# A change to a kernel

A Trainium2 kernel in Tile. Each change is traced through the code before it is run; then its result is given, and at the end why.

## The inputs

From the reference program:

~~~python
D_MODEL = 2048
BATCH = 1
SEQ = 256
DEPTH = 2
N_MIXERS = 2
N_RET_LAYERS = (DEPTH + 1) // 2
N_MLA_LAYERS = DEPTH // 2
RET_QK_DIM = 256
RET_HEADS = D_MODEL // RET_QK_DIM
RET_V_DIM = 2 * RET_QK_DIM
RET_QK = RET_HEADS * RET_QK_DIM
RET_VD = RET_HEADS * RET_V_DIM
RET_IN = 2 * RET_QK + 2 * RET_VD
RET_CHUNK = 128
MLA_NOPE = 128
MLA_ROPE = 64
MLA_V = 128
MLA_HEADS = D_MODEL // MLA_V
MLA_Q_LORA = D_MODEL // 4
MLA_KV_LORA = 512
MLA_IN = MLA_Q_LORA + MLA_KV_LORA + MLA_ROPE
MLA_Q_BLOCK = 128
D_FF = -(-8 * D_MODEL // (3 * 256)) * 256
ROPE_THETA = 10000.0
NORM_EPS = 1e-6
POS_OFFSET_MAX = 4096
kernel_name = "hybrid_retention_mla_swiglu_sandwich"
_drawn_inputs = setup_inputs
def setup_inputs(seed: int = 0) -> dict:
    key = jax.random.key(seed)
    ks = jax.random.split(key, 17)
    f32 = jnp.float32
    def w(k, shape, fan_in):
        return jax.random.normal(k, shape, f32) * (fan_in ** -0.5)
    def gain(k, shape):
        return 1.0 + 0.02 * jax.random.normal(k, shape, f32)
    x = jax.random.normal(ks[0], (BATCH, SEQ, D_MODEL), f32)
    positions = (jnp.arange(SEQ, dtype=jnp.int32)[None, :]
                 + jax.random.randint(ks[1], (BATCH, 1), 0, POS_OFFSET_MAX, dtype=jnp.int32))
    return {
        "x": x,
        "positions": positions,
        "norm_mix_pre": gain(ks[2], (DEPTH, D_MODEL)),
        "norm_mix_post": gain(ks[3], (DEPTH, D_MODEL)),
        "norm_ffn_pre": gain(ks[4], (DEPTH, D_MODEL)),
        "norm_ffn_post": gain(ks[5], (DEPTH, D_MODEL)),
        "ret_w_in": w(ks[6], (N_RET_LAYERS, D_MODEL, RET_IN), D_MODEL),
        "ret_gn_g": gain(ks[7], (N_RET_LAYERS, RET_VD)),
        "ret_w_out": w(ks[8], (N_RET_LAYERS, RET_VD, D_MODEL), RET_VD),
        "mla_w_in": w(ks[9], (N_MLA_LAYERS, D_MODEL, MLA_IN), D_MODEL),
        "mla_g_q": gain(ks[10], (N_MLA_LAYERS, MLA_Q_LORA)),
        "mla_g_kv": gain(ks[11], (N_MLA_LAYERS, MLA_KV_LORA)),
        "mla_w_uq": w(ks[12], (N_MLA_LAYERS, MLA_Q_LORA, MLA_HEADS * (MLA_NOPE + MLA_ROPE)), MLA_Q_LORA),
        "mla_w_ukv": w(ks[13], (N_MLA_LAYERS, MLA_KV_LORA, MLA_HEADS * (MLA_NOPE + MLA_V)), MLA_KV_LORA),
        "mla_w_out": w(ks[14], (N_MLA_LAYERS, MLA_HEADS * MLA_V, D_MODEL), MLA_HEADS * MLA_V),
        "ffn_w_gu": w(ks[15], (DEPTH, D_MODEL, 2 * D_FF), D_MODEL),
        "ffn_w_down": w(ks[16], (DEPTH, D_FF, D_MODEL), D_FF),
    }
def setup_inputs(seed=0):
    import zlib
    import numpy as np
    out = dict(_drawn_inputs(seed))
    spreads = {}
    factors = {'norm_ffn_post': 3.124, 'mla_g_q': 5.276, 'mla_g_kv': 3.812}
    for name, (base, spread) in spreads.items():
        noise = np.random.default_rng([zlib.crc32(name.encode()), seed]).standard_normal(out[name].shape)
        drawn = base * np.exp(spread * noise) if base else spread * noise
        out[name] = __import__('jax').numpy.asarray(drawn.astype(out[name].dtype))
    for name, factor in factors.items():
        out[name] = (out[name] * factor).astype(out[name].dtype)
    return out
~~~

## The kernel

This version passes the check below. Parts that the changes do not touch are left out, as marked.

~~~python
import math
from contextlib import ExitStack
import concourse.bass as bass
import concourse.tile as tile
from concourse import mybir
from concourse._compat import with_exitstack
F32 = mybir.dt.float32
F32R = mybir.dt.float32r
I32 = mybir.dt.int32
AF = mybir.ActivationFunctionType
ALU = mybir.AluOpType
PSUM = bass.MemoryType.PSUM
P = 128
SEQ = 256
D = 2048
DT = D // P
NT = SEQ // P
EPS = 1e-6
RH, RK, RV = 8, 256, 512
FF = 5632
AH, NOPE, ROPE, AV = 16, 128, 64, 128
QD = NOPE + ROPE
LORA = 512
NF_R, NF_M = RK // 2, ROPE // 2
# ... lines 25 to 34 stand in the diff
MAGIC = 1.5 * 2.0**23
def _split_two_pi():
    parts, rest = [], 2.0 * math.pi
    for _ in range(3):
        unit = 2.0 ** (math.floor(math.log2(rest)) - 11)
        part = math.floor(rest / unit) * unit
        parts.append(part)
        rest -= part
    return parts
@with_exitstack
def trunk(
# ... lines 46 to 51 left out
    g_mix_post: bass.AP,
    g_ffn_post: bass.AP,
    ret_qk: bass.AP,
    ret_vg: bass.AP,
# ... lines 56 to 59 left out
    mla_out: bass.AP,
    w_gu: bass.AP,
    w_down: bass.AP,
    out: bass.AP,
):
    nc = tc.nc
    nc.scalar.preload_act_table_set("silu_and_others")
    sb = ctx.enter_context(tc.tile_pool(name="sb", bufs=1))
# ... lines 68 to 72 left out
    junk = sb.tile([P, 512], mybir.dt.bfloat16, tag="junk", name="junk")
# ... lines 74 to 77 left out
        for _ in range(n):
            nc.tensor.matmul(warm, idle[:, 0:P], idle, start=True, stop=True)
    use(7)
    xs = sb.tile([P, NT, D], F32, tag="xs", name="xs")
# ... lines 82 to 92 left out
    def small(n, tag, bufs, name):
        return sb.tile([P, n], F32, tag=tag, bufs=bufs, name=name)
# ... lines 95 to 102 left out
    todo = []
# ... lines 104 to 116 left out
    def rotary_tables():
        with tc.tile_pool(name="rot", bufs=1) as rp:
# ... lines 119 to 125 left out
            def rounded(src, scale, name):
                a = rp.tile([P, NT, NF], F32, tag="rot", bufs=7, name=f"{name}_a")
                nc.vector.tensor_scalar(
                    a, src, scalar1=scale, scalar2=MAGIC, op0=ALU.mult, op1=ALU.add
# ... lines 130 to 135 left out
            kl = rp.tile([P, NT, NF], F32, tag="rot", bufs=7, name="kl")
            nc.vector.scalar_tensor_tensor(
                out=kl, in0=kh, scalar=-4096.0, in1=k, op0=ALU.mult, op1=ALU.add
            )
            r = ang
            for n, part in enumerate(_split_two_pi()):
                for m, (count, factor) in enumerate(((kh, 4096.0), (kl, 1.0))):
                    nxt = rp.tile([P, NT, NF], F32, tag="rot", bufs=7, name=f"r{n}{m}")
                    nc.vector.scalar_tensor_tensor(
                        out=nxt, in0=count, scalar=-part * factor, in1=r, op0=ALU.mult, op1=ALU.add
# ... lines 146 to 148 left out
            rc = rp.tile([P, NT, NF], F32, tag="rot", bufs=7, name="rc")
            nc.vector.tensor_scalar(rc, r, scalar1=lim, scalar2=-lim, op0=ALU.min, op1=ALU.max)
            ra = rp.tile([P, NT, NF], F32, tag="rot", bufs=7, name="ra")
            nc.vector.scalar_tensor_tensor(
                out=ra, in0=rc, scalar=-1.0, in1=rc, op0=ALU.mult, op1=ALU.max
            )
            rb = rp.tile([P, NT, NF], F32, tag="rot", bufs=7, name="rb")
            nc.vector.tensor_scalar(
                rb, ra, scalar1=-1.0, scalar2=math.pi / 2, op0=ALU.mult, op1=ALU.add
# ... lines 158 to 160 left out
    tp7 = ctx.enter_context(tc.tile_pool(name="tp7", bufs=1))
    wp = ctx.enter_context(tc.tile_pool(name="wp", bufs=1))
    RAW, WB = 4, 5
    def split(hi, lo, src, g=None):
        if g is None:
            nc.scalar.copy(out=hi, in_=src)
            nc.vector.tensor_sub(out=lo, in0=src, in1=hi.bitcast(F32))
        else:
            nc.scalar.activation(out=hi, in_=src, func=AF.Copy, scale=g)
            nc.vector.scalar_tensor_tensor(
                out=lo, in0=src, scalar=g, in1=hi.bitcast(F32), op0=ALU.mult, op1=ALU.subtract
            )
    def weights(load, parts, name):
        raw = wp.tile([P, 1024], F32, tag="raw", bufs=RAW, name=f"{name}_raw")
        load(raw)
        hi = wp.tile([P, 1024], F32R, tag="whi", bufs=WB, name=f"{name}_hi")
# ... lines 177 to 183 stand in the diff
        nc.vector.tensor_sub(out=sums[:, 0], in0=a10, in1=a11)
        nc.vector.tensor_sub(out=sums[:, 1], in0=sums[:, 0], in1=a00)
# ... lines 186 to 212 stand in the diff
            banks = [[mm_bank(f"{name}_b{t}{c}") for c in range(2)] for t in range(NT)]
        else:
            cols = banks[1]
            banks = banks[0]
# ... lines 217 to 219 left out
        def product(bank, a, b):
            for i, j in ((0, 0), (0, 1), (1, 0)):
                plan.append(("mm", bank, lambda a=a, i=i: a()[i], lambda b=b, j=j: b()[j]))
        def run(t, kt, cs):
            for i, j in ((0, 0), (0, 1), (1, 0)):
                for c in cs:
                    a, n = cols[c]
                    plan.append((
                        "mm", (t, c), lambda kt=kt, c=c, i=i: lhs(kt, t, c)[i],
                        lambda kt=kt, a=a, n=n, j=j: w[kt][j][:, a : a + n],
                    ))
        def runs(t, some, by_bank):
            if by_bank:
                for c in range(2):
                    for kt in some:
                        run(t, kt, (c,))
                    if t == 1 and c == 0 and between is not None:
                        plan.append(("do", lambda: between(banks)))
            else:
                for kt in some:
# ... lines 240 to 255 stand in the diff
                1: (1, lambda: lhs(k0, 0, 0), b(k0, 0)), 2: ((0, 0), lambda: lhs(k1, 0, 0), b(k1, 0)),
                3: ((0, 1), s[3], b(k1, 1)), 4: ((1, 0), lambda: lhs(k1, 1, 0), t[4]),
                5: (5, s[0], t[1]), 6: (6, s[1], t[2]), 7: (7, s[2], t[3]),
            }
            for i in (1, 6, 5, 7, 2, 3, 4) if final else (1, 2, 3, 5, 7, 6, 4):
                product(*m[i])
# ... lines 262 to 274 stand in the diff
            src = parts[t, c]
            nc.vector.tensor_tensor(out=banks[t][c], in0=banks[t][c], in1=src, op=ALU.add)
        def adds(t):
            for c in range(2):
                plan.append(("add", (t, c), lambda c=c: add(t, c)))
        sevens = sorted(sevens)
        after = 2 * sevens[-1] + 2 if sevens else kts
        held = [[], []]
        for kt in range(kts):
            plan.append(("do", lambda kt=kt: load_one(kt)))
            if kt // 2 in sevens:
                if kt % 2:
                    p = kt // 2
                    plan.append(("do", lambda p=p: sums(p)))
                    if p == sevens[0]:
                        plan.append(("do", m_banks))
                    seven(p, p == sevens[-1])
                    if p == sevens[-1]:
                        plan.append(("do", combine))
                continue
            for t in range(NT):
                held[t].append(kt)
            last = kt == kts - 1
            if last or kt < kts - tail:
                runs(0, held[0], last and tail > 1)
                held[0] = []
# ... lines 301 to 304 left out
            pairs = after <= kt < after + 4 and kt % 2 == after % 2
            if last or lead <= kt + 1 < kts - max(skew - 1, 0) and not pairs:
                runs(1, held[1], last and skew > 1)
                held[1] = []
        begun, closed, added = set(), set(), set()
        ends = {}
        for n, e in enumerate(plan):
            if e[0] == "add":
                added.add(e[1])
# ... lines 314 to 316 left out
        for n, e in enumerate(plan):
            if e[0] == "do":
                e[1]()
            elif e[0] == "add":
                e[2]()
                added.add(e[1])
            else:
                bank = e[1]
                out = banks[bank[0]][bank[1]][:, 0 : cols[bank[1]][1]] if isinstance(bank, tuple) else ms[bank]
                nc.tensor.matmul(
                    out, e[2](), e[3](), start=bank not in begun, stop=ends[bank, bank in added] == n,
                    skip_group_check=bank in added,
                )
# ... lines 330 to 360 stand in the diff
        for j in range(n):
# ... lines 362 to 375 stand in the diff
    def rms(ssq, n, tag, name):
        s = small(1, "s1", 4, f"{name}_s")
        nc.vector.tensor_reduce(out=s, in_=ssq, axis=mybir.AxisListType.X, op=ALU.add)
        v = small(1, "v1", 4, f"{name}_v")
# ... lines 380 to 387 stand in the diff
            make(t, i)
            norm_piece(t, i, ssq[t], col)
# ... lines 390 to 398 stand in the diff
        def parted(half, b):
            ah = wp.tile([P, 2, NT, P], F32R, tag="ah", bufs=3, name=f"{name}_ah")
            al = wp.tile([P, 2, NT, P], F32R, tag="al", bufs=3, name=f"{name}_al")
# ... lines 402 to 415 stand in the diff
            for c in range(4):
                sl = slice(c * 512, (c + 1) * 512)
                update(t, 4 * c, 4)
                nc.sync.dma_start(out=ov[:, t, sl], in_=xs[:, t, sl])
        if not last:
# ... lines 421 to 442 stand in the diff
                    squares(banks[t][c], ssq[t][:, col : col + 1])
                    if col == 2:
                        part = small(1, "s1", 4, f"{name}_s{t}")
                        nc.vector.tensor_reduce(
                            out=part, in_=ssq[t][:, 0:3], axis=mybir.AxisListType.X, op=ALU.add
                        )
                        rest = small(1, "v1", 4, f"{name}_v{t}")
                        nc.vector.tensor_scalar(
                            rest, part, scalar1=1.0 / D, scalar2=EPS, op0=ALU.mult, op1=ALU.add
                        )
                    if col == 3:
                        mean = small(1, "m1", 4, f"{name}_m{t}")
                        nc.vector.tensor_scalar(
                            mean, ssq[t][:, 3:4], scalar1=1.0 / D, scalar2=rest, op0=ALU.mult, op1=ALU.add
                        )
                        r[t] = rsqrt(mean, 1, "ry", 4, f"{name}_r{t}")
            def scaled(banks, t):
# ... lines 460 to 467 stand in the diff
                if last:
                    scaled(banks, 0)
                    finish(0)
                else:
                    piece(0, 0)
# ... lines 473 to 486 stand in the diff
        if last:
            finish(1)
        else:
            for k, t, i in NEXT:
                later(k, lambda t=t, i=i: piece(t, i))
    def retention():
        first = [small(len(PIECES), "nxt", 4, f"first{t}") for t in range(NT)]
        def load_x(c, t):
            nc.sync.dma_start(
                out=xs[:, t, c * 512 : (c + 1) * 512], in_=xv[:, t, c * 512 : (c + 1) * 512]
            )
        def load_constants():
            nc.sync.dma_start(out=pos_i, in_=pos)
# ... lines 500 to 511 stand in the diff
        later(0, lambda: use(3))
        nc.sync.dma_start(out=gcol, in_=gains)
        for k, c, t in ((1, 0, 1), (2, 1, 0), (3, 1, 1), (5, 2, 0), (6, 2, 1), (8, 3, 0), (9, 3, 1)):
            later(k, lambda c=c, t=t: load_x(c, t))
# ... lines 516 to 518 left out
            (7, 0, 3), (7, 1, 3), (10, 0, 4), (10, 1, 4),
        ):
            later(k, lambda t=t, i=i: norm_piece(t, i, first[t], G_MIX))
        def qk_group(gq):
# ... lines 523 to 534 stand in the diff
            def rotated(banks, rope_c, rope_s, rp):
                res = []
                for t in range(NT):
                    bc = rope_c[:, t, :][:, None, None, :].to_broadcast([P, 2, 2, NF_R])
                    bs = rope_s[:, t, :][:, None, None, :].to_broadcast([P, 2, 2, NF_R])
                    ab = []
                    for c in range(2):
                        v = banks[t][c].rearrange("p (h two f) -> p h two f", h=2, two=2)
                        a = rp.tile([P, 2, 2, NF_R], F32, tag="ra", bufs=2, name="rope_a")
                        b = rp.tile([P, 2, 2, NF_R], F32, tag="rb", bufs=2, name="rope_b")
                        nc.vector.tensor_tensor(out=a, in0=v, in1=bc, op=ALU.mult)
                        nc.vector.tensor_tensor(out=b, in0=v, in1=bs, op=ALU.mult)
                        ab.append((a, b))
                    for a, b in ab:
                        o = rp.tile([P, 2, 2, NF_R], F32, tag="ro", bufs=4, name="rope_o")
                        nc.vector.tensor_sub(out=o[:, :, 0, :], in0=a[:, :, 0, :], in1=b[:, :, 1, :])
                        nc.vector.tensor_add(out=o[:, :, 1, :], in0=b[:, :, 0, :], in1=a[:, :, 1, :])
                        res.append(o.rearrange("p h two f -> p (h two) f"))
                return res
            def head_scores(gq, rot, rp):
                dec = rp.tile([P, 2, 3 * P], F32, tag="dec", bufs=1, name=f"dec{gq}")
                nc.sync.dma_start(
                    out=dec,
                    in_=consts[:, C_DEC + gq * 6 * P : C_DEC + (gq + 1) * 6 * P].rearrange(
# ... lines 559 to 561 left out
                qkT = rp.tile([P, 2, 4, NT, P], F32, tag="qkT", bufs=1, name=f"qkT{gq}")
                def transposes(t, c):
                    tp = misc_bank(f"rtp{gq}{t}{c}")
                    for j in range(4):
                        nc.tensor.transpose(tp[:, j * P : (j + 1) * P], rot[2 * t + c][:, j, :], ident)
                    nc.scalar.copy(
                        out=qkT[:, c, :, t, :], in_=tp.rearrange("p (j q) -> p j q", j=4)
                    )
                def products(h2):
                    sc = misc_bank(f"rsc{gq}{h2}")
                    for kb, (a, n) in enumerate(((0, 2 * P), (2 * P, P))):
# ... lines 573 to 588 left out
            with tc.tile_pool(name="rt_q", bufs=1) as rp:
                rope_c = rp.tile([P, NT, NF_R], F32, name="rope_c")
                rope_s = rp.tile([P, NT, NF_R], F32, name="rope_s")
                for gq in range(4):
                    banks = qk_group(gq)
                    if gq == 0:
                        rx = [rms(first[t], D, "rx", f"first_r{t}") for t in range(NT)]
# ... lines 596 to 604 left out
            with tc.tile_pool(name="rt_v", bufs=1) as rp:
                yT = rp.tile([P, RH * 4, NT, P], F32, name="yT")
                def mixed(h, t, pr, v, sg):
# ... lines 608 to 613 left out
                    for n, (left, right) in enumerate(terms):
                        nc.tensor.matmul(y, left, right, start=n == 0, stop=n == len(terms) - 1)
                    st = rp.tile([P, 6], F32, tag="bst", bufs=4, name="bst")
                    nc.vector.bn_stats(out=st, in_=y)
                    mv = rp.tile([P, 2], F32, tag="bmv", bufs=4, name="bmv")
                    nc.vector.bn_aggr(out=mv, in_=st)
                    ve = rp.tile([P, 1], F32, tag="bve", bufs=4, name="bve")
                    nc.vector.tensor_scalar(ve, mv[:, 1:2], scalar1=EPS, scalar2=None, op0=ALU.add)
                    rs = rsqrt(ve, 1, "grs", 4, "grs")
                    z = rp.tile([P, RV], F32, tag="z", bufs=2, name="z")
                    nc.vector.scalar_tensor_tensor(
                        out=z, in0=y, scalar=mv[:, 0:1], in1=sg[:, t, :],
                        op0=ALU.subtract, op1=ALU.mult,
                    )
                    nc.vector.tensor_scalar(z, z, scalar1=rs, scalar2=None, op0=ALU.mult)
# ... lines 629 to 640 left out
                for h in range(RH):
                    if h:
                        banks = vg_group(h)
                    vh = rp.tile([P, NT, RV], F32R, tag="vh", bufs=1, name=f"vh{h}")
                    vl = rp.tile([P, NT, RV], F32R, tag="vl", bufs=1, name=f"vl{h}")
                    ph = rp.tile([P, 3 * P], F32R, tag="ph", bufs=1, name=f"ph{h}")
                    pl = rp.tile([P, 3 * P], F32R, tag="pl", bufs=1, name=f"pl{h}")
                    split(ph, pl, scores[h])
                    sg = rp.tile([P, NT, RV], F32, tag="sg", bufs=1, name=f"sg{h}")
                    for t in range(NT):
                        split(vh[:, t, :], vl[:, t, :], banks[t][0], rx[t])
                        nc.scalar.activation(
                            out=sg[:, t, :], in_=banks[t][1], func=AF.Silu, scale=rx[t]
                        )
                    for t in range(NT):
                        later(2 + t, lambda h=h, t=t, pr=(ph, pl), v=(vh, vl), sg=sg: mixed(h, t, pr, v, sg))
                def sums():
# ... lines 658 to 668 stand in the diff
        with tc.tile_pool(name=f"ff{i}", bufs=1) as fp:
            aT = fp.tile([P, FF // P, NT, P], F32, name=f"aT{i}")
            def transposes(j, t, a):
                tp = misc_bank(f"ftp{i}{j}{t}")
                for b in range(4):
                    nc.tensor.transpose(tp[:, b * P : (b + 1) * P], a[:, b * P : (b + 1) * P], ident)
                nc.scalar.copy(
# ... lines 676 to 682 stand in the diff
                else:
# ... lines 684 to 708 stand in the diff
            oT = mp.tile([P, AH, NT, P], F32, name="oT")
            c_hi = mp.tile([P, 8, NT, P], F32R, name="c_hi")
            c_lo = mp.tile([P, 8, NT, P], F32R, name="c_lo")
            krT = mp.tile([P, 2, NT, P], F32, name="krT")
            nc.vector.memset(krT, 0.0)
            scale = {}
            def rotate(pool, src, c, s, n, dst, name):
                bc = c[:, None, None, :].to_broadcast([P, n, 2, NF_M])
                bs = s[:, None, None, :].to_broadcast([P, n, 2, NF_M])
                a = pool.tile([P, n, 2, NF_M], F32, tag="ra", bufs=2, name=f"{name}a")
                b = pool.tile([P, n, 2, NF_M], F32, tag="rb", bufs=2, name=f"{name}b")
                nc.vector.tensor_tensor(out=a, in0=src, in1=bc, op=ALU.mult)
                nc.vector.tensor_tensor(out=b, in0=src, in1=bs, op=ALU.mult)
                nc.vector.tensor_sub(out=dst[:, :, 0, :], in0=a[:, :, 0, :], in1=b[:, :, 1, :])
                nc.vector.tensor_add(out=dst[:, :, 1, :], in0=b[:, :, 0, :], in1=a[:, :, 1, :])
            with tc.tile_pool(name="ml_c", bufs=1) as cp:
                kr_raw = cp.tile([P, DT, ROPE], F32, name="kr_raw")
                kr_w = cp.tile([P, DT, 2, ROPE], F32R, name="kr_w")
                krp = cp.tile([P, 2, NT, P], F32, name="krp")
                def kr_weights():
                    nc.sync.dma_start(out=kr_raw, in_=mla_kr)
                    for kt in range(DT):
                        split(
# ... lines 732 to 735 left out
                def kept(banks, t):
                    for c in range(2):
                        cv = cp.tile([P, LORA], F32, tag="cv", bufs=4, name=f"cv{t}{c}")
                        if c:
                            nc.vector.tensor_copy(out=cv, in_=banks[t][c])
                        else:
                            nc.scalar.copy(out=cv, in_=banks[t][c])
                        cs[t, c] = cv
                def latents(t, c):
# ... lines 745 to 749 left out
                    k4 = slice(4 * c, 4 * c + 4)
                    split(c_hi[:, k4, t, :], c_lo[:, k4, t, :], tp.rearrange("p (j q) -> p j q", j=4))
                def first_done(banks):
                    kept(banks, 0)
                    for c in range(2):
                        latents(0, c)
                banks = group(
                    h_lhs, DT, tile_load(mla_c, 0, "mc"), "mc", lead=4, skew=4, tail=2,
                    between=first_done,
                )
                kept(banks, 1)
                kr_bank = mm_bank("kr")
# ... lines 762 to 768 stand in the diff
                    later(2, lambda c=c: latents(1, c))
                for t in range(NT):
                    rx = rx_next[t]
                    sq = mp.tile([P, 2], F32, tag="csq", bufs=2, name=f"csq{t}")
# ... lines 773 to 775 left out
                    nc.vector.tensor_scalar(
                        r2, rx, scalar1=rx, scalar2=1.0 / LORA, op0=ALU.mult, op1=ALU.mult
                    )
                    v = mp.tile([P, 2], F32, tag="cvar", bufs=2, name="cvar")
                    nc.vector.tensor_scalar(v, sq, scalar1=r2, scalar2=EPS, op0=ALU.mult, op1=ALU.add)
                    rr = rsqrt(v, 2, "crs", 2, f"crs{t}")
                    s = mp.tile([P, 2], F32, tag="cscl", bufs=2, name=f"cscl{t}")
                    nc.vector.tensor_scalar(s, rr, scalar1=rx, scalar2=None, op0=ALU.mult)
                    sqs = mp.tile([P, 1], F32, tag="cqs", bufs=2, name=f"cqs{t}")
                    nc.vector.tensor_scalar(
                        sqs, s[:, 0:1], scalar1=QD**-0.5, scalar2=None, op0=ALU.mult
                    )
                    tabs = {}
                    for what, r in (("k", rx), ("q", sqs)):
                        for nm, src in (("c", cos_t), ("s", sin_t)):
                            tb = mp.tile([P, NF_M], F32, name=f"tab{what}{nm}{t}")
                            nc.vector.tensor_scalar(
                                tb, src[:, t, NF_R:NF], scalar1=r, scalar2=None, op0=ALU.mult
                            )
                            tabs[what + nm] = tb
                    scale[t] = sqs, s[:, 1:2], tabs
                def rotary_key():
                    tp = misc_bank("krtp")
                    for t in range(NT):
# ... lines 800 to 806 left out
                        rotate(
                            cp, kr[:, 0:ROPE].rearrange("p (n two f) -> p n two f", n=1, two=2),
                            tabs["kc"], tabs["ks"], 1, kr2[:, 0:1], "kr",
# ... lines 810 to 820 left out
                def pair_products(hp):
                    name = f"uq{hp}"
                    def load(kt):
                        def dma(raw):
                            nc.sync.dma_start(out=raw[:, 0 : 2 * QD + 512], in_=mla_up[hp, kt])
                        return weights(
                            dma, [(0, 2 * QD, gain(G_Q, kt)), (2 * QD, 512, gain(G_KV, kt))], f"{name}_w{kt}"
                        )
                    def lhs(kt, t, c):
                        return c_hi[:, c * 4 + kt, t, :], c_lo[:, c * 4 + kt, t, :]
                    qb = [[mm_bank(f"q{hp}{t}{c}") for c in range(2)] for t in range(NT)]
                    return group(
                        lhs, 4, load, name, lead=2 if hp else 4, banks=(qb, [(0, 2 * QD), (2 * QD, 512)])
                    )
                qb = pair_products(0)
            with tc.tile_pool(name="ml_a", bufs=1) as ap:
                def attention(hp, qb):
                    qkT = ap.tile([P, 4, NT, P], F32, tag="aqkT", bufs=1, name=f"aqkT{hp}")
# ... lines 839 to 867 left out
                    def rotary():
                        tp = misc_bank(f"artp{hp}")
# ... lines 870 to 874 left out
                        nc.scalar.copy(out=qrT, in_=tp[:, 0 : 2 * P].rearrange("p (t q) -> p t q", t=NT))
                    ps_ = {}
                    def scores(h):
                        sc = misc_bank(f"asc{hp}{h}")
# ... lines 879 to 886 left out
                        nc.vector.tensor_tensor(
                            out=sc[:, P : 3 * P], in0=sc[:, P : 3 * P], in1=mask, op=ALU.add
                        )
                        mx = ap.tile([P, 2], F32, tag="mx", bufs=4, name="mx")
                        sums = ap.tile([P, 2], F32, tag="sums", bufs=4, name="sums")
                        e = ap.tile([P, 3 * P], F32, tag="ex", bufs=2, name="ex")
                        for t, sl in ((1, slice(0, 2 * P)), (0, slice(2 * P, 3 * P))):
                            nc.vector.tensor_reduce(
                                out=mx[:, t : t + 1], in_=sc[:, sl], axis=mybir.AxisListType.X,
                                op=ALU.max, negate=True,
                            )
                            nc.scalar.activation(
                                out=e[:, sl], in_=sc[:, sl], func=AF.Exp, bias=mx[:, t : t + 1],
                                accum_out=sums[:, t : t + 1],
# ... lines 901 to 912 stand in the diff
                            nc.tensor.transpose(
                                tp[:, b * P : (b + 1) * P], ps_[h][:, a * P : (a + 1) * P], ident
                            )
                        pT = ap.tile([P, 3 * P], F32, tag="pT", bufs=2, name="pT")
                        nc.vector.tensor_copy(out=pT, in_=tp[:, 0 : 3 * P])
                        def values():
                            o = misc_bank(f"ao{hp}{h}")
# ... lines 920 to 925 left out
                            nc.scalar.copy(
                                out=oT[:, hp * 2 + h, :, :],
# ... lines 928 to 933 left out
                    for h in range(2):
                        later(2 + h, lambda h=h: scores(h))
                        later(4 + h, lambda h=h: mixed(h))
                for hp in range(AH // 2):
# ... lines 938 to 944 stand in the diff
    swiglu(1)
def _constants():
    import numpy as np
# ... lines 948 to 958 left out
    diag = np.where(i[None, :] <= i[:, None], 0.0, -1e30)
# ... lines 960 to 962 left out
    for h in range(RH):
        lg = float(np.log1p(-np.exp2(np.float32(-5.0 - h))))
        inner = np.where(rel >= 0, np.exp(lg * np.maximum(rel, 0)), 0.0)
# ... lines 966 to 970 left out
def kernel(**inputs):
# ... lines 972 to 984 left out
    def sliced(w, n):
        k = w.shape[0] // P
        return np.ascontiguousarray(w.reshape(k, P, -1, n).transpose(2, 0, 1, 3))
    def paired(w):
        k = w.shape[0] // P
        w = w.reshape(k, P, 2, -1, 512).transpose(3, 0, 1, 2, 4)
        return np.ascontiguousarray(w).reshape(-1, k, P, 1024)
    arrays = {
        "x": a["x"].reshape(SEQ, D),
# ... lines 994 to 996 left out
        "g_mix_post": a["norm_mix_post"],
        "g_ffn_post": a["norm_ffn_post"],
        "ret_qk": paired(a["ret_w_in"][0][:, : 2 * D]),
        "ret_vg": paired(a["ret_w_in"][0][:, 2 * D :]),
        "ret_out": sliced(a["ret_w_out"][0], 1024),
        "mla_c": sliced(a["mla_w_in"][0][:, : 2 * LORA], 1024),
        "mla_kr": np.ascontiguousarray(
            a["mla_w_in"][0][:, 2 * LORA :].reshape(DT, P, ROPE).transpose(1, 0, 2)
# ... lines 1005 to 1007 left out
        ),
        "mla_out": sliced(a["mla_w_out"][0], 1024),
        "w_gu": np.stack([paired(w) for w in a["ffn_w_gu"]]),
# ... lines 1011 to 1017 stand in the diff
        for n, v in arrays.items()
    ]
    o = nc.dram_tensor("out", (SEQ, D), F32, kind="ExternalOutput").ap()
# ... lines 1021 to 1023 left out
    return r.results[0]["out"].reshape(1, SEQ, D)
~~~

## The check

Each version is built for the chip and then run in the instruction-level simulator with its race detector on. The run must end, and the outputs must be finite and agree with the reference within bounds. A version can fail by a data race, a semaphore race, a deadlock, NaN or inf, wrong values, a read of memory that it has not written, or a refusal by the build. The simulator fills memory that was never written with NaN and refuses most reads of bytes that still belong to an earlier tile. Tile gives a tile its slot at its first write; tiles of one tag take their slots in the order in which the code first writes them, while other ready work may be reordered; a deadlock over slots is found when the kernel is built. The race detector takes semaphore waits and drains, with what follows from them, as order. Queue order serves between TensorE's matmuls and transposes, except in the row-tile case below; on another engine it does not order a compute instruction's write after an earlier compute instruction's read, whatever the distance. It also counts as data races, when nothing orders them, two engines on one PSUM bank and 32-partition quadrant, reads included; two matmuls from different row tiles of one tiling mode into one bank and quadrant; and two Pool instructions in which different Q7 cores both read or both write the same 16 partitions, the cores being counted from each operand's start partition. A wait on an engine's compute instruction covers its earlier compute instructions. Most reads of SBUF or PSUM bytes last written under another tensor's name are refused, padding included.

## Change 1, to the kernel above

~~~diff
--- before.py
+++ after.py
@@ -25,10 +25,11 @@
 NF = NF_R + NF_M
 G_MIX, G_FFN, G_GN, G_Q, G_KV = 0, 32, 64, 96, 100
 NG = 104
-GU_SEVENS = (2, 3, 5)
-DN_SEVENS = (2, 5, 8, 11, 14, 17)
-RTO_SEVENS = (2, 6, 10)
-RET_SEVENS = (2, 4)
+GU_SEVENS = (1, 2, 4, 5)
+DN_SEVENS = ((4, 6, 9, 11, 13, 16, 18), (1, 4, 6, 9, 11, 13, 16, 18))
+RTO_SEVENS = ((4, 7, 9, 11), (1, 4, 7, 9, 11))
+RET_SEVENS = (2, 4, 5)
+AHEAD = 5
 C_INV, C_ID, C_MASK, C_TWICE = 0, NF, NF + P, NF + 3 * P
 C_DEC = C_TWICE + ROPE
 NC = C_DEC + RH * 3 * P
@@ -177,7 +178,7 @@
         lo = wp.tile([P, 1024], F32R, tag="wlo", bufs=WB, name=f"{name}_lo")
         for a, n, g in parts:
             split(hi[:, a : a + n], lo[:, a : a + n], raw[:, a : a + n], g)
-        return hi, lo, raw
+        return hi, lo
     def gain(col, kt):
         return None if col is None else gcol[:, col + kt : col + kt + 1]
     def left_sums(a00, a01, a10, a11, sums, hi, lo):
@@ -186,27 +187,51 @@
         nc.vector.tensor_sub(out=sums[:, 2], in0=a00, in1=a10)
         nc.vector.tensor_add(out=sums[:, 3], in0=sums[:, 1], in1=a01)
         split(hi, lo, sums)
-    def right_sums(raw0, raw1, name):
-        b00, b01 = raw0[:, 0:512], raw0[:, 512:1024]
-        b10, b11 = raw1[:, 0:512], raw1[:, 512:1024]
-        res = {}
-        ta = tp7.tile([P, 1024], F32, tag="tsum", bufs=2, name=f"{name}_ta")
-        tb = tp7.tile([P, 1024], F32, tag="tsum", bufs=2, name=f"{name}_tb")
-        t1, t3, t2, t4 = ta[:, 0:512], ta[:, 512:1024], tb[:, 0:512], tb[:, 512:1024]
-        nc.vector.tensor_add(out=t1, in0=b00, in1=b01)
-        nc.vector.tensor_add(out=t3, in0=b01, in1=b11)
-        nc.vector.tensor_add(out=t2, in0=t1, in1=b11)
-        nc.vector.tensor_add(out=t4, in0=t2, in1=b10)
-        for both, src, n in ((ta, (1, 3), "a"), (tb, (2, 4), "b")):
-            hi = wp.tile([P, 1024], F32R, tag="whi", bufs=WB, name=f"{name}_t{n}hi")
-            lo = wp.tile([P, 1024], F32R, tag="wlo", bufs=WB, name=f"{name}_t{n}lo")
-            split(hi, lo, both)
-            for i, k in enumerate(src):
-                sl = slice(i * 512, (i + 1) * 512)
-                res[k] = hi[:, sl], lo[:, sl]
-        return res
+    def begin_seven(w, g, p, pool, tag, bufs, name):
+        k0, k1 = 2 * p, 2 * p + 1
+        raw = tp7.tile([P, 3, 512], F32, tag="raws", bufs=2, name=f"{name}_r")
+        nc.sync.dma_start(out=raw[:, 0, :], in_=w[g, k0, :, 0:512])
+        nc.sync.dma_start(
+            out=raw[:, 1:3, :], in_=w[g, k1].rearrange("p (i c) -> p i c", i=2)
+        )
+        sums = pool.tile([P, 4, 512], F32, tag=tag, bufs=bufs, name=f"{name}_t")
+        nc.scalar.copy(out=sums[:, 0:2, :], in_=raw[:, 0:3:2, :])
+        nc.gpsimd.dma_start(
+            out=sums[:, 0:2, :], in_=w[g, k0, :, 512:1024][:, None, :].to_broadcast([P, 2, 512]),
+            accum_op=ALU.add,
+        )
+        return raw, sums
+    def split_seven(raw, sums, name):
+        nc.vector.tensor_add(out=sums[:, 2, :], in0=sums[:, 0, :], in1=raw[:, 2, :])
+        nc.vector.tensor_add(out=sums[:, 3, :], in0=sums[:, 2, :], in1=raw[:, 1, :])
+        res = []
+        for n, src in (("0", raw[:, 0:1, :]), ("1", raw[:, 1:3, :]), ("a", sums[:, 0:2, :]), ("b", sums[:, 2:4, :])):
+            hi = wp.tile([P, 1024], F32R, tag="whi", bufs=WB, name=f"{name}_{n}hi")
+            lo = wp.tile([P, 1024], F32R, tag="wlo", bufs=WB, name=f"{name}_{n}lo")
+            m = 512 * src.shape[1]
+            split(hi[:, 0:m], lo[:, 0:m], src.rearrange("p i c -> p (i c)"))
+            res.append((hi, lo))
+        def half(x, i):
+            return tuple(y[:, i * 512 : (i + 1) * 512] for y in x)
+        w0, w1, a, b = res
+        return w0, w1, {1: half(a, 0), 3: half(a, 1), 2: half(b, 0), 4: half(b, 1)}
+    def ahead(seq, begin):
+        at = [(n, p) for n, (pairs, _) in enumerate(seq) for p in range(pairs)]
+        first = {}
+        for i, x in enumerate(at):
+            first[x] = i
+        todo = [{} for _ in seq]
+        begun = [{} for _ in seq]
+        for n, (_, sevens) in enumerate(seq):
+            for p in sevens:
+                m, q = at[max(first[n, p] - AHEAD, 0)]
+                def fn(n=n, p=p):
+                    begun[n][p] = begin(n, p)
+                todo[m].setdefault(q, []).append(fn)
+        return list(zip(todo, begun))
     def group(
-        lhs, kts, load, name, lead=2, skew=0, tail=0, banks=None, between=None, sevens=(), left=None
+        lhs, kts, load, name, lead=2, skew=0, tail=0, banks=None, between=None, sevens=(), left=None,
+        early=({}, {}), each=None,
     ):
         cols = [(0, 512), (512, 512)]
         if banks is None:
@@ -240,16 +265,22 @@
                     run(t, kt, (0, 1))
         def load_one(kt):
             step()
-            w[kt] = load(kt, True) if kt % 2 == 0 and kt // 2 in sevens else load(kt)
+            if kt % 2:
+                for fn in early[0].get(kt // 2, ()):
+                    fn()
+            if each is not None:
+                each(kt)
+            if kt // 2 not in sevens:
+                w[kt] = load(kt)
         def sums(p):
-            w["t", p] = right_sums(w[2 * p][2], w[2 * p + 1][2], f"{name}_w{p}")
+            w[2 * p], w[2 * p + 1], w["t", p] = split_seven(*early[1][p], f"{name}_w{p}")
         def m_banks():
             for i, bank in ((1, mm_bank), (6, mm_bank), (5, misc_bank), (7, misc_bank)):
                 ms[i] = bank(f"{name}_m{i}")
         def seven(p, final):
             k0, k1 = 2 * p, 2 * p + 1
             def b(kt, c):
-                return lambda: tuple(x[:, c * 512 : (c + 1) * 512] for x in w[kt][:2])
+                return lambda: tuple(x[:, c * 512 : (c + 1) * 512] for x in w[kt])
             s = [lambda i=i: tuple(x[:, i] for x in left(p)) for i in range(4)]
             t = {i: (lambda i=i: w["t", p][i]) for i in range(1, 5)}
             m = {
@@ -262,13 +293,12 @@
         parts = {}
         def combine():
             def kept(n):
-                return wp.tile([P, 512], F32, tag="mv", bufs=3, name=f"{name}_mv{n}")
-            m1, u, v = kept(0), kept(1), kept(2)
+                return wp.tile([P, 512], F32, tag="mv", bufs=4, name=f"{name}_mv{n}")
+            m1, u, v, x = (kept(n) for n in range(4))
             nc.scalar.copy(out=m1, in_=ms[1])
             nc.vector.tensor_add(out=u, in0=ms[6], in1=m1)
             nc.vector.tensor_add(out=v, in0=ms[7], in1=u)
             nc.vector.tensor_sub(out=u, in0=ms[5], in1=u)
-            x = tp7.tile([P, 1024], F32, tag="tsum", bufs=2, name=f"{name}_mx")[:, 0:512]
             nc.vector.tensor_sub(out=x, in0=ms[5], in1=v)
             parts.update({(0, 0): m1, (0, 1): u, (1, 0): v, (1, 1): x})
         def add(t, c):
@@ -330,31 +360,33 @@
                 begun.add(bank)
         return banks
     def tile_load(w, g, name, halves=0):
-        def load(kt, first_half=False):
-            n = 512 if kt < halves or first_half else 1024
+        def load(kt):
+            n = 512 if kt < halves else 1024
             def dma(raw):
-                for a in range(0, 1024, 512 if kt < halves else 1024):
-                    m = 512 if kt < halves else 1024
-                    nc.sync.dma_start(out=raw[:, a : a + m], in_=w[g, kt, :, a : a + m])
-            parts = [(a, n, None) for a in range(0, 512 if first_half else 1024, n)]
-            return weights(dma, parts, f"{name}_w{kt}")
+                for a in range(0, 1024, n):
+                    nc.sync.dma_start(out=raw[:, a : a + n], in_=w[g, kt, :, a : a + n])
+            return weights(dma, [(a, n, None) for a in range(0, 1024, n)], f"{name}_w{kt}")
         return load
     hp = ctx.enter_context(tc.tile_pool(name="hp", bufs=1))
-    hT = hp.tile([P, DT, 2, NT, P], F32R, tag="hT", name="hT")
+    hT = {}
+    def hx(k):
+        if k // 4 not in hT:
+            hT[k // 4] = hp.tile([P, 4, 2, NT, P], F32R, tag="h8", bufs=4, name="hT")
+        return hT[k // 4]
     PIECES = ((0, 2), (2, 2), (4, 4), (8, 4), (12, 4))
     watch = [None]
-    def watched(sevens, tiles):
-        made, held = {}, {}
+    def watched(sevens):
+        made, held, tiles = {}, {}, [None]
         def seen(t, k0, n, part):
             for p in sevens:
                 if k0 <= 2 * p < k0 + n:
                     held[t, p] = part[:, 2 * p - k0], part[:, 2 * p - k0 + 1]
                     if (1 - t, p) in held:
-                        f, hi, lo = tiles(len(made))
+                        f, hi, lo = tiles[0](len(made))
                         left_sums(*held[0, p], *held[1, p], f, hi, lo)
                         made[p] = hi, lo
         watch[0] = seen
-        return made
+        return made, tiles
     def norm_piece(t, i, ssq, col):
         k0, n = PIECES[i]
         tp = misc_bank(f"htp{t}{i}")
@@ -362,14 +394,14 @@
             nc.tensor.transpose(
                 tp[:, j * P : (j + 1) * P], xs[:, t, (k0 + j) * P : (k0 + j + 1) * P], ident
             )
-        ks = slice(k0, k0 + n)
-        part = wp.tile([P, 512], F32, tag="mv", bufs=3, name=f"hx{t}{i}")
+        ks = slice(k0 % 4, k0 % 4 + n)
+        part = wp.tile([P, 512], F32, tag="mv", bufs=4, name=f"hx{t}{i}")
         part = part[:, 0 : n * P].rearrange("p (j q) -> p j q", j=n)
         nc.vector.tensor_tensor(
             out=part, in0=tp[:, 0 : n * P].rearrange("p (j q) -> p j q", j=n),
             in1=gcol[:, col + k0 : col + k0 + n][:, :, None].to_broadcast([P, n, P]), op=ALU.mult,
         )
-        split(hT[:, ks, 0, t, :], hT[:, ks, 1, t, :], part)
+        split(hx(k0)[:, ks, 0, t, :], hx(k0)[:, ks, 1, t, :], part)
         if watch[0] is not None:
             watch[0](t, k0, n, part)
         later(1, lambda: squares(xs[:, t, k0 * P : (k0 + n) * P], ssq[:, i : i + 1]))
@@ -380,8 +412,11 @@
         nc.vector.tensor_scalar(v, s, scalar1=1.0 / n, scalar2=EPS, op0=ALU.mult, op1=ALU.add)
         return rsqrt(v, 1, tag, 4, f"{name}_r")
     def h_lhs(kt, t, c):
-        return hT[:, kt, 0, t, :], hT[:, kt, 1, t, :]
+        return hx(kt)[:, kt % 4, 0, t, :], hx(kt)[:, kt % 4, 1, t, :]
+    def begin_input():
+        hT.clear()
     rx_next = [None] * NT
+    gu_next = [None]
     NEXT = ((1, 0, 2), (3, 1, 0), (3, 1, 1), (4, 1, 2), (5, 0, 3), (6, 1, 3), (8, 0, 4), (9, 1, 4))
     def next_input(make, ssq, name, col):
         def piece(t, i):
@@ -390,9 +425,15 @@
             if i == len(PIECES) - 1:
                 later(2, lambda: rx_next.__setitem__(t, rms(ssq[t], D, "rx", f"{name}{t}")))
         return piece
-    yg = sb.tile([P, NT, D], F32, tag="yg", name="yg")
-    def closing(act, kts, w, g_post, col, name, skew=4, sevens=(), sums=None):
+    def y_tile(name):
+        return sb.tile([P, D], F32, tag="y8", bufs=2, name=name)
+    def closing(act, kts, w, g_post, col, name, gain_tile, skew=4, sevens=((), ()), sums=None):
         last = col is None
+        yg, gp = [], [None]
+        early = ahead(
+            [(kts // 2, s) for s in sevens],
+            lambda half, p: begin_seven(w, half, p, hp, "h8", 4, f"{name}{half}_{p}"),
+        )
         ssq = [small(4, "ssq", 4, f"{name}_ssq{t}") for t in range(NT)]
         r = {}
         parts = {}
@@ -402,14 +443,14 @@
             a = act(2 * b, 2)
             split(ah, al, a)
             parts[half, b] = ah, al
-            if b in sevens:
+            if b in sevens[half]:
                 f, hi, lo = sums()
                 left_sums(a[:, 0, 0], a[:, 1, 0], a[:, 0, 1], a[:, 1, 1], f, hi, lo)
                 parts["s", half, b] = hi, lo
         def update(t, k0, n):
             sl = slice(k0 * P, (k0 + n) * P)
             nc.vector.scalar_tensor_tensor(
-                out=xs[:, t, sl], in0=yg[:, t, sl], scalar=r[t], in1=xs[:, t, sl],
+                out=xs[:, t, sl], in0=yg[t][:, sl], scalar=r[t], in1=xs[:, t, sl],
                 op0=ALU.mult, op1=ALU.add,
             )
         def finish(t):
@@ -421,22 +462,24 @@
             nxt = [small(len(PIECES), "nxt", 4, f"{name}_nx{t}") for t in range(NT)]
             piece = next_input(lambda t, i: update(t, *PIECES[i]), nxt, f"{name}_x", col)
         parted(0, 0)
+        if not last:
+            begin_input()
         for half in range(2):
-            gp = sb.tile([P, 1024], F32, tag="gp", name=f"{name}_gp")
-            nc.sync.dma_start(
-                out=gp, in_=g_post[half * 1024 : (half + 1) * 1024].partition_broadcast(P)
-            )
             def lhs(kt, t, c):
                 ah, al = parts[half, kt // 2]
                 return ah[:, kt % 2, t, :], al[:, kt % 2, t, :]
             slices = tile_load(w, half, f"{name}{half}")
-            def load(kt, *first_half):
+            def each(kt):
+                if kt == 8:
+                    gp[0] = gain_tile(f"{name}_gp")
+                    nc.sync.dma_start(
+                        out=gp[0], in_=g_post[half * 1024 : (half + 1) * 1024].partition_broadcast(P)
+                    )
                 if kt % 2 == 0:
                     if kt + 2 < kts:
                         parted(half, kt // 2 + 1)
                     elif half == 0:
                         parted(1, 0)
-                return slices(kt, *first_half)
             def stats(banks, t):
                 for c in range(2):
                     col = half * 2 + c
@@ -460,8 +503,8 @@
                 for c in range(2):
                     col = half * 2 + c
                     nc.vector.tensor_tensor(
-                        out=yg[:, t, col * 512 : (col + 1) * 512], in0=banks[t][c],
-                        in1=gp[:, c * 512 : (c + 1) * 512], op=ALU.mult,
+                        out=yg[t][:, col * 512 : (col + 1) * 512], in0=banks[t][c],
+                        in1=gp[0][:, c * 512 : (c + 1) * 512], op=ALU.mult,
                     )
             def first_done(banks):
                 stats(banks, 0)
@@ -473,14 +516,15 @@
                     piece(0, 1)
                     scaled(banks, 0)
             banks = group(
-                lhs, kts, load, f"{name}{half}", skew=skew if half else 0, tail=2 if half else 0,
-                between=first_done if half else None, sevens=sevens,
-                left=lambda p, half=half: parts["s", half, p],
+                lhs, kts, slices, f"{name}{half}", skew=skew if half else 0, tail=2 if half else 0,
+                between=first_done if half else None, sevens=sevens[half],
+                left=lambda p, half=half: parts["s", half, p], early=early[half], each=each,
             )
             if half:
                 stats(banks, 1)
                 scaled(banks, 1)
             else:
+                yg += [y_tile(f"{name}_y{t}") for t in range(NT)]
                 for t in range(NT):
                     stats(banks, t)
                     scaled(banks, t)
@@ -500,12 +544,16 @@
             nc.sync.dma_start(out=cst[:, 0:C_ID], in_=consts[:, 0:C_ID])
             nc.sync.dma_start(out=cst[:, C_MASK:C_DEC], in_=consts[:, C_MASK:C_DEC])
         def tiles(n):
-            f, hi, lo = (
-                wp.tile([P, 4, P], d, tag=tag, bufs=3, name=f"rx{tag}")
-                for d, tag in ((F32, "ah"), (F32R, "ah"), (F32R, "al"))
-            )
+            f = wp.tile([P, 4, P], F32, tag="mv", bufs=4, name="rxf")
+            hi = wp.tile([P, 4, P], F32R, tag="ah", bufs=3, name="rxh")
+            lo = wp.tile([P, 4, P], F32R, tag="al", bufs=3, name="rxl")
             return f, hi, lo
-        ins = watched(RET_SEVENS, tiles)
+        ins, where = watched(RET_SEVENS)
+        where[0] = tiles
+        early = ahead(
+            [(DT // 2, RET_SEVENS if n else ()) for n in range(4 + RH)],
+            lambda n, p: begin_seven(*((ret_qk, n) if n < 4 else (ret_vg, n - 4)), p, sb, "y8", 2, f"ret{n}_{p}"),
+        )
         load_x(0, 0)
         later(0, lambda: norm_piece(0, 0, first[0], G_MIX))
         later(0, lambda: norm_piece(0, 1, first[0], G_MIX))
@@ -523,12 +571,13 @@
             name = f"rqk{gq}"
             return group(
                 h_lhs, DT, tile_load(ret_qk, gq, name, 0 if gq else 1), name, lead=2 if gq else 3,
-                sevens=RET_SEVENS if gq else (), left=lambda p: ins[p],
+                sevens=RET_SEVENS if gq else (), left=lambda p: ins[p], early=early[gq],
             )
         def vg_group(h):
             name = f"rvg{h}"
             return group(
-                h_lhs, DT, tile_load(ret_vg, h, name), name, sevens=RET_SEVENS, left=lambda p: ins[p]
+                h_lhs, DT, tile_load(ret_vg, h, name), name, sevens=RET_SEVENS, left=lambda p: ins[p],
+                early=early[4 + h],
             )
         with tc.tile_pool(name="rt_s", bufs=1) as sp:
             scores = {}
@@ -658,11 +707,13 @@
                     both = ("vh", "vl")[sums.n % 2]
                     sums.n += 1
                     s = rp.tile([P, 2, 4, P], F32R, tag=both, bufs=1, name="rs")
-                    f = rp.tile([P, 4, P], F32, tag="sg", bufs=1, name="rsf")
+                    f = wp.tile([P, 4, P], F32, tag="mv", bufs=4, name="rsf")
                     return f, s[:, 0], s[:, 1]
                 sums.n = 0
+                gu_next[0] = watched(GU_SEVENS)
                 closing(
                     lambda k0, n: yT[:, k0 : k0 + n], RH * 4, ret_out, g_mix_post[0], G_FFN, "rto",
+                    lambda name: rp.tile([P, 1024], F32, tag="sg", bufs=1, name=name),
                     sevens=RTO_SEVENS, sums=sums,
                 )
     def swiglu(i):
@@ -676,7 +727,7 @@
                     out=aT[:, j * 4 : j * 4 + 4, t, :], in_=tp.rearrange("p (j q) -> p j q", j=4)
                 )
             def sums(n=0):
-                f = fp.tile([P, 4, P], F32, tag="sf", bufs=2, name=f"sf{i}")
+                f = wp.tile([P, 4, P], F32, tag="mv", bufs=4, name=f"sf{i}")
                 if n < 2:
                     hi = fp.tile([P, 4, P], F32R, tag="sa", bufs=4, name=f"sh{i}")
                     lo = fp.tile([P, 4, P], F32R, tag="sa", bufs=4, name=f"sl{i}")
@@ -684,25 +735,33 @@
                     hi = wp.tile([P, 4, P], F32R, tag="ah", bufs=3, name=f"sh{i}")
                     lo = wp.tile([P, 4, P], F32R, tag="al", bufs=3, name=f"sl{i}")
                 return f, hi, lo
-            ins = watched(GU_SEVENS, sums)
+            ins, where = gu_next[0]
+            where[0] = sums
+            early = ahead(
+                [(DT // 2, GU_SEVENS if j else ()) for j in range(FF // 512)],
+                lambda j, p: begin_seven(w_gu[i], j, p, sb, "y8", 2, f"gu{i}_{j}_{p}"),
+            )
             for j in range(FF // 512):
                 name = f"gu{i}_{j}"
                 banks = group(
                     h_lhs, DT, tile_load(w_gu[i], j, name), name, lead=2 if j else 4,
-                    sevens=GU_SEVENS if 0 < j else (), left=lambda p: ins[p],
+                    sevens=GU_SEVENS if j else (), left=lambda p: ins[p], early=early[j],
                 )
                 watch[0] = None
+                both = fp.tile([P, NT, 512], F32, tag="fa", bufs=1, name="fa")
                 for t in range(NT):
                     sg = fp.tile([P, 512], F32, tag="fsg", bufs=2, name="fsg")
                     nc.scalar.activation(out=sg, in_=banks[t][0], func=AF.Silu, scale=rx_next[t])
-                    a = fp.tile([P, 512], F32, tag="fa", bufs=2, name="fa")
+                    a = both[:, t, :]
                     nc.vector.scalar_tensor_tensor(
                         out=a, in0=banks[t][1], scalar=rx_next[t], in1=sg, op0=ALU.mult, op1=ALU.mult
                     )
                     later(2 + t, lambda j=j, t=t, a=a: transposes(j, t, a))
             closing(
                 lambda k0, n: aT[:, k0 : k0 + n], FF // P, w_down[i], g_ffn_post[i],
-                None if i else G_MIX + DT, f"dn{i}", sevens=DN_SEVENS, sums=sums,
+                None if i else G_MIX + DT, f"dn{i}",
+                lambda name: fp.tile([P, 1024], F32, tag="fa", bufs=1, name=name),
+                sevens=DN_SEVENS, sums=sums,
             )
     def mla():
         with tc.tile_pool(name="ml", bufs=1) as mp:
@@ -762,7 +821,7 @@
                 for kt in range(DT):
                     nc.tensor.matmul(
                         kr_bank, kr_w[:, kt].rearrange("p a c -> p (a c)"),
-                        hT[:, kt].rearrange("p a t q -> p (a t q)"), start=kt == 0, stop=kt == DT - 1,
+                        hx(kt)[:, kt % 4].rearrange("p a t q -> p (a t q)"), start=kt == 0, stop=kt == DT - 1,
                     )
                 nc.scalar.copy(out=krp, in_=kr_bank.rearrange("p (a t q) -> p a t q", a=2, t=NT))
                 for c in range(2):
@@ -901,12 +960,11 @@
                             )
                         ri = ap.tile([P, 2], F32, tag="ri", bufs=4, name="ri")
                         nc.vector.reciprocal(out=ri, in_=sums)
-                        p = ap.tile([P, 3 * P], F32, tag="p", bufs=2, name="p")
                         for t, sl in ((1, slice(0, 2 * P)), (0, slice(2 * P, 3 * P))):
                             nc.vector.tensor_scalar(
-                                p[:, sl], e[:, sl], scalar1=ri[:, t : t + 1], scalar2=None, op0=ALU.mult
-                            )
-                        ps_[h] = p
+                                e[:, sl], e[:, sl], scalar1=ri[:, t : t + 1], scalar2=None, op0=ALU.mult
+                            )
+                        ps_[h] = e
                     def mixed(h):
                         tp = misc_bank(f"ptp{hp}{h}")
                         for a, b in ((2, 0), (0, 1), (1, 2)):
@@ -938,7 +996,11 @@
                     if hp:
                         qb = pair_products(hp)
                     attention(hp, qb)
-                closing(lambda k0, n: oT[:, k0 : k0 + n], AH, mla_out, g_mix_post[1], G_FFN + DT, "mlo")
+                gu_next[0] = watched(GU_SEVENS)
+                closing(
+                    lambda k0, n: oT[:, k0 : k0 + n], AH, mla_out, g_mix_post[1], G_FFN + DT, "mlo",
+                    lambda name: ap.tile([P, 1024], F32, tag="aqkT", bufs=1, name=name),
+                )
     retention()
     swiglu(0)
     mla()
@@ -1011,7 +1073,7 @@
         "w_down": np.stack([sliced(w, 1024) for w in a["ffn_w_down"]]),
     }
     nc = bacc.Bacc(
-        "TRN2", target_bir_lowering=False, num_devices=1, dynamic_dma_scratch_size=2048
+        "TRN2", target_bir_lowering=False, num_devices=1, dynamic_dma_scratch_size=1024
     )
     args = [
         nc.dram_tensor(n, v.shape, mybir.dt.from_np(v.dtype), kind="ExternalInput").ap()
~~~

### Trace

1. Diff, in order.
 - Constants: more seven-product pairs; per-half tuples for `DN_SEVENS` and `RTO_SEVENS`; `AHEAD = 5`.
 - `weights` returns two tiles. `right_sums` gives way to `begin_seven` (tag `raws` x2, a sums tile in `h8` or `y8`, an accumulating Pool DMA), `split_seven` and `ahead`.
 - `group`: `early`, `each`; `combine` takes four `mv` tiles.
 - `hT` becomes four lazy `h8` tiles, cleared by `begin_input`. `watched` gets late-bound tiles, and `mv` has 4 slots.
 - `closing`: `yg` becomes two `y8` tiles; `gp` moves to tags `sg`, `fa`, `aqkT` at `kt == 8`.
 - Retention and swiglu: `f` goes to `mv`; `fa` is one [P,2,512] tile. Attention normalises `e` in place. DMA scratch goes from 2048 to 1024.

2. Algebra of the sums. `raw[:,0]` = b00, `raw[:,1]` = b10, `raw[:,2]` = b11. `raw[:, 0:3:2]` picks b00 and b11. The DMA adds b01 to both, giving t1 = b00+b01 and t3 = b11+b01. Then `sums[:,2]` = t1+b11 = t2 and `sums[:,3]` = t2+b10 = t4. The return maps a to {1,3} and b to {2,4}, equal to the removed code. w0 is filled only in 0:512; of k0, the products use only `b(k0, 0)`. No unwritten half is read.

3. The accumulating DMA. It is issued from gpsimd, and the Trainium skill's DMA page ties accumulate to SWDGE. Both sides are fp32. The destination names each element once; only the source repeats, which that page allows. Its warning concerns another access of the same bytes in flight. The writer before is `nc.scalar.copy(out=sums[:, 0:2, :])` and the reader after is `split_seven`; both touch the same tile, so tracked dependencies put semaphores between them. Is 1024 of scratch too small? The transfer is 256 runs of 2 KiB, about 16 plus a completion per engine on the write side. At 16 B each that is 272 B per engine on that side; how the builder divides the ring is not printed.

4. `ahead`, by hand. Swiglu, j=1, p=1: index 9, minus 5 is 4, so begun at (0,4), kt=9 of j=0. Retention (1,2): index 10, begun at (0,5). dn half 0, p=4: clamped to (0,0), run at kt=1; p=6 at pair 1. dn half 1, p=1: index 23, begun at (0,18), kt=37. Every begin precedes its `split_seven`, and `early[gq]`, `early[4 + h]`, `early[j]` and `early[half]` are all passed. No `begun[p]` is missing.

5. Can `raws`, with two slots, form a cycle? For gu, begins up to five pairs ahead can leave three outstanding. The third raw waits for the first one's `split_seven`, which needs `whi` slots and earlier matmuls but nothing of the third. Other ready work may pass it, so this is delay only.

6. `whi`/`wlo`, five slots. A seven takes four, as before. Trips for gu: kt=0 is held for t=1; kt=1 meets `lead <= kt+1` and runs; kt=2,3 is a seven with nothing held. After 12, pairs hold one until kt=13. dn half 1: last 18, after=38; kt=40..43 held, four weights. rto half 1: kt=28..31, four. All fit in five.

7. PSUM. `m_banks` takes two misc banks from the first seven until `combine`. Does a deferred misc use fall inside? gu now opens at kt=3, but `load_one(3)` calls `step()` before `m_banks`. Transposes are at `later(2 + t)`, with steps 2 and 3 falling at kt=2 and 3 if 0 is the next step. The piece steps up to 9 fall in j=0, which has no sevens. Closing half 1 opens at kt=3, and the printed half-0 tail queues no misc work. Retention still opens at kt=5 but closes at 11 instead of 9. The `later` counts of `head_scores` are left out, so that stretch of two steps stays unconfirmed.

8. `mv`, four slots, with parts held across t. Allocations after a closing: (0,0), (0,1), (0,2), (1,0), (1,1), f1. When f1 is requested, (0,1), (0,2) and (1,1) live, so with f1 that is four. Then (0,2), (1,2), f2; then (0,3), (1,3), f4 and f5 in turn. Would rotation give a slot to something still needed? The earlier three-slot order put (0,2) and (1,2) three allocations apart while both were read by one `left_sums`; that order built, so slots come from a free pool. `combine` takes four, and they are released by the adds. The next f within a closing is in the following half; in gu and retention the parts and f's precede the first combine.

9. `watched` before its tiles. `gu_next[0] = watched(GU_SEVENS)` precedes closing, so piece (0,1) with k=2,3 is seen. The first `left_sums` needs t=1, queued by NEXT at step 3, after `where[0] = sums`. No None is called. Four made entries: two in `sa` (4 slots), two in `ah`/`al`, leaving one of three for dn's `parted(0, 0)`. Retention holds three of three `ah` and `al`; `parted(0, 0)` comes after vg group 7, and its slot frees by matmuls already emitted. No cycle.

10. `h8`. dn sums tiles wait for the old `hT` readers, all emitted. `hT.clear()` runs only for a non-last closing, after the last `h_lhs` of that layer, kr matmuls included. New tiles are written by `norm_piece` before use: pieces (0,2) and (2,2) share tile 0 with `k0 % 4` = 0 and 2, and (4,4) uses 0:4. Every slice is covered.

11. `y8`. `y_tile` is allocated after half 0, when the begun tiles of gu or retention are consumed. In gu j=0 the first begin comes at kt=9, after the step-9 update; were it earlier, it would wait on an update that does not depend on it.

12. `gp` reuse. `sg` (4096 B) is last read by `mixed(7)`, queued at steps 2 and 3; `fa` by transposes at 2 and 3; `aqkT` by scores at 2 and 3. `gp` is written at kt=8 and first read in `scaled`, after the group in half 0 and in `first_done` in half 1. The half-1 copy waits for half-0 `scaled`. `aqkT` is 4·2·128·4 = 4096 B, the same size.

13. In-place `e`: identical input and output elements, two disjoint slices. `ex` with two slots holds heads 0 and 1 until `mixed`; the next pair's scores come a group later.

14. Space: `raws` 12288 − `tsum` 8192 + one `mv` 2048 − `gp` 4096 = +2048 B, with `h8` and `y8` equal to what they replace. Scratch falls by 1024 if it counts per partition; `ff` loses 4096 more and `ml_a` 3072. The absolute total cannot be formed, so about 1 KiB of growth in `rt_q`, `rt_v` and `ml_c` is a residual risk.

15. Values: the added sevens repeat exact algebra with hi/lo splits, so rounding grows slightly. No index error was found.

16. Weighing. No certain fault follows from the printed lines. Residual risks are the longer misc window in retention, a tight space total, and tolerance. The riskiest new access is the accumulating DMA into `sums[:, 0:2, :]`, closed by the tracked copy before it and `split_seven` after it on the same tile. The forecast is a pass.

Verdict before the run: it passes the check (chance of passing: 77 in 100).

### Result

The version passed the check. It also gave the right result on a Trainium2 chip.

## Why change 1 passed

A near version deadlocked:

~~~text
DeadlockException: Deadlock detected!
Tile rsf_5208 (needed by I-5209, InstTensorTensor from kernel.py::185) is waiting for a slot of tag 'z' of pool 'rt_v' (bufs=2); all of that tag's slots are held by z_5096, z_5136.
Tile rto_gp_6031 (needed by I-6032, InstDMACopy from kernel.py::475) is waiting for a slot of tag 'sg' of pool 'rt_v' (bufs=1); all of that tag's slots are held by rto_gp_5251.
Tile rto0_11_r_5385 (needed by I-5386, InstDMACopy from kernel.py::193) is waiting for a slot of tag 'raws' of pool 'tp7' (bufs=2); all of that tag's slots are held by rto0_7_r_5179, rto0_9_r_5257.
[cut]
~~~

From that version to this one:

~~~diff
--- before.py
+++ after.py
@@ -708,5 +708,5 @@
                     sums.n += 1
                     s = rp.tile([P, 2, 4, P], F32R, tag=both, bufs=1, name="rs")
-                    f = rp.tile([P, 4, P], F32, tag="z", bufs=2, name="rsf")
+                    f = wp.tile([P, 4, P], F32, tag="mv", bufs=4, name="rsf")
                     return f, s[:, 0], s[:, 1]
                 sums.n = 0
@@ -728,5 +728,5 @@
                 )
             def sums(n=0):
-                f = fp.tile([P, 4, P], F32, tag="sf", bufs=1, name=f"sf{i}")
+                f = wp.tile([P, 4, P], F32, tag="mv", bufs=4, name=f"sf{i}")
                 if n < 2:
                     hi = fp.tile([P, 4, P], F32R, tag="sa", bufs=4, name=f"sh{i}")
~~~

The near version broke at the left-sum scratch in `closing` for `rto`. `f, hi, lo = sums()` runs inside `parted`, in code order after head 7's two `mixed` calls, which are queued at steps 2 and 3; the message shows that two `z` tiles still hold their slots. The first `RTO_SEVENS` entry of half 0 is 4, so this happens at kt=6.

The near version put `f` in tag `z` of `rt_v`, with two slots. Its message shows `rsf_5208` waiting on `z_5096` and `z_5136`; both are `z` tiles, whose only printed maker is `mixed`. The `raws` wait (`rto0_11_r_5385` behind `rto0_7_r_5179` and `rto0_9_r_5257`) and the `sg` wait (`rto_gp_6031` behind `rto_gp_5251`) likely follow from that stall. The list is cut and the last readers of `z` are not printed, so the closing edge of the cycle is not known.

The passing line is `f = wp.tile([P, 4, P], F32, tag="mv", bufs=4, name="rsf")`. Before this point `mv` serves `norm_piece` parts, earlier `f` tiles and `combine`. The last retention `combine` tiles are freed by group 7's adds, which precede `closing`, so no `z` reader holds the slot.

The deciding rule comes from the message: a first write needs a free slot of its tag, and a cycle of such waits is refused while building.

The trace in hindsight. The forecast was right. Step 8 did most, counting `mv` to four live tiles, but it never set the first `rsf` against `z` tiles still held from `mixed`, where the near version stuck.

Step 5 is false in "can leave three outstanding": with `GU_SEVENS = (1, 2, 4, 5)` and `AHEAD = 5`, begins run at pair indices 4, 5, 7 and 8 before the first split at 9, so four are outstanding against two `raws` slots. Its delay-only finding holds for this build.

Steps 7 and 11 rest on left-out `later`/`step` lines. Step 3 leaves ring division open and step 14 the total. The pass settles scratch, space, the retention misc window and tolerance in the simulator; the separate chip run gave the right result.

To carry over. When scratch moves into a shared slot tag, list the tiles still live in that tag when the scratch is first written, deferred work of the preceding phase included, and check that their release does not depend on the new tile.
